# A change to a kernel

A Trainium2 kernel in raw Bass. Each change is traced through the code before it is run; then its result is given, and at the end why.

## The inputs

From the reference program:

~~~python
D_MODEL = 1024
BATCH = 1
SEQ = 256
DEPTH = 2
N_MIXERS = 2
D_FF = 2816
NORM_EPS = 1e-6
N_NORMS = 6
MACARON_WEIGHT = 0.5
GLA_HEADS = 4
GLA_DK = D_MODEL // 2
GLA_DV = D_MODEL
GLA_HK = GLA_DK // GLA_HEADS
GLA_HV = GLA_DV // GLA_HEADS
GLA_RANK = 16
GLA_GATE_NORMALIZER = 16.0
GLA_CHUNK = 64
GLA_IN = 2 * GLA_DK + 2 * GLA_DV + GLA_RANK
SSD_EXPAND = 2
SSD_DI = SSD_EXPAND * D_MODEL
SSD_HEADDIM = 64
SSD_HEADS = SSD_DI // SSD_HEADDIM
SSD_STATE = 128
SSD_GROUPS = 8
SSD_HPG = SSD_HEADS // SSD_GROUPS
SSD_CONV = 4
SSD_CHUNK = 64
SSD_CONV_DIM = SSD_DI + 2 * SSD_GROUPS * SSD_STATE
SSD_IN = SSD_DI + SSD_CONV_DIM + SSD_HEADS
kernel_name = 'hybrid_gla_ssd_macaron_sandwich'
_drawn_inputs = setup_inputs
def setup_inputs(seed: int = 0) -> dict:
    key = jax.random.key(seed)
    ks = jax.random.split(key, 20)
    f32 = jnp.float32
    n_gla = (DEPTH + 1) // 2
    n_ssd = DEPTH // 2
    def nrm(k, shape, scale):
        return jax.random.normal(k, shape, f32) * scale
    x = nrm(ks[0], (BATCH, SEQ, D_MODEL), 1.0)
    ffn_w_gate = nrm(ks[1], (DEPTH, 2, D_MODEL, D_FF), D_MODEL ** -0.5)
    ffn_w_up = nrm(ks[2], (DEPTH, 2, D_MODEL, D_FF), D_MODEL ** -0.5)
    ffn_w_down = nrm(ks[3], (DEPTH, 2, D_FF, D_MODEL), D_FF ** -0.5)
    norm_gain = 1.0 + nrm(ks[4], (DEPTH, N_NORMS, D_MODEL), 0.05)
    gla_w_in = nrm(ks[5], (n_gla, D_MODEL, GLA_IN), D_MODEL ** -0.5)
    gla_w_gk2 = nrm(ks[6], (n_gla, GLA_RANK, GLA_DK), GLA_RANK ** -0.5)
    gla_b_gk = nrm(ks[7], (n_gla, GLA_DK), 0.1)
    gla_norm = 1.0 + nrm(ks[8], (n_gla, GLA_DV), 0.05)
    gla_w_out = nrm(ks[9], (n_gla, GLA_DV, D_MODEL), GLA_DV ** -0.5)
    ssd_w_in = nrm(ks[10], (n_ssd, D_MODEL, SSD_IN), D_MODEL ** -0.5)
    ssd_conv_w = nrm(ks[11], (n_ssd, SSD_CONV, SSD_CONV_DIM), SSD_CONV ** -0.5)
    ssd_conv_b = nrm(ks[12], (n_ssd, SSD_CONV_DIM), 0.05)
    dt0 = jnp.exp(jax.random.uniform(ks[13], (n_ssd, SSD_HEADS), f32, math.log(1e-3), math.log(0.1)))
    ssd_dt_bias = dt0 + jnp.log(-jnp.expm1(-dt0))
    ssd_A_log = jnp.log(jax.random.uniform(ks[14], (n_ssd, SSD_HEADS), f32, 1.0, 16.0))
    ssd_D = 1.0 + nrm(ks[15], (n_ssd, SSD_HEADS), 0.1)
    ssd_norm = 1.0 + nrm(ks[16], (n_ssd, SSD_DI), 0.05)
    ssd_w_out = nrm(ks[17], (n_ssd, SSD_DI, D_MODEL), SSD_DI ** -0.5)
    return {'x': x, 'ffn_w_gate': ffn_w_gate, 'ffn_w_up': ffn_w_up, 'ffn_w_down': ffn_w_down,
            'norm_gain': norm_gain, 'gla_w_in': gla_w_in, 'gla_w_gk2': gla_w_gk2, 'gla_b_gk': gla_b_gk,
            'gla_norm': gla_norm, 'gla_w_out': gla_w_out, 'ssd_w_in': ssd_w_in, 'ssd_conv_w': ssd_conv_w,
            'ssd_conv_b': ssd_conv_b, 'ssd_dt_bias': ssd_dt_bias, 'ssd_A_log': ssd_A_log, 'ssd_D': ssd_D,
            'ssd_norm': ssd_norm, 'ssd_w_out': ssd_w_out}
def setup_inputs(seed=0):
    import zlib
    import numpy as np
    out = dict(_drawn_inputs(seed))
    spreads = {}
    factors = {}
    for name, (base, spread) in spreads.items():
        noise = np.random.default_rng([zlib.crc32(name.encode()), seed]).standard_normal(out[name].shape)
        drawn = base * np.exp(spread * noise) if base else spread * noise
        out[name] = __import__('jax').numpy.asarray(drawn.astype(out[name].dtype))
    for name, factor in factors.items():
        out[name] = (out[name] * factor).astype(out[name].dtype)
    return out
~~~

## The kernel

This version passes the check below. Parts that the changes do not touch are left out, as marked.

~~~python
from contextlib import ExitStack
import concourse.bass as bass
from concourse import mybir
ALU = mybir.AluOpType
ACT = mybir.ActivationFunctionType
F32 = mybir.dt.float32
F32R = mybir.dt.float32r
I32 = mybir.dt.int32
P = 128
T = 256
NT = T // P
D = 1024
KD = D // P
D_FF = 2816
UW = 256
# ... lines 16 to 18 left out
CH = 64
HPG = 4
HD = 64
GLA_H = 4
GLA_RANK = 16
SSD_G = 8
SSD_H = 32
# ... lines 26 to 38 stand in the diff
def uses_in(kind, slot):
    if kind == "ffn":
        return (0, 0, NF - NF // 2, NF // 2)[slot]
    first = (-1, -1, 0, 0)[slot] if kind in PAIRED else 0
# ... lines 43 to 75 left out
class Links:
    def __init__(self, eng, sem):
        self.eng, self.sem, self.base, self.k = eng, sem, 0, 0
    def __call__(self, ins):
        self.start(ins)
        self.wait()
    def start(self, ins):
        self.k += 1
        ins.then_inc(self.sem, 1)
    def wait(self):
        self.eng.wait_ge(self.sem, self.base + self.k)
    def body(self, i, start, per):
        self.before = self.base + self.k
        self.base, self.k = i * per + (self.before - start * per), 0
    def after(self, n, per):
        assert self.k == per, (self.k, per)
        self.base, self.k = self.before + n * per, 0
def trunk(nc, x, ffn_w_gate, ffn_w_up, ffn_w_down, norm_gain, gla_w_in, gla_w_gk2, gla_b_gk,
          gla_norm, gla_w_out, ssd_w_in, ssd_conv_w, ssd_conv_b, ssd_dt_bias, ssd_A_log, ssd_D,
          ssd_norm, ssd_w_out, out):
    with ExitStack() as ctx:
        def sb(name, shape, dt=F32):
            return ctx.enter_context(nc.sbuf_tensor(name, shape, dt))
        def sem(name):
            return ctx.enter_context(nc.semaphore(name))
        raw = sb("raw", [P, 4, UNIT])
        ws = sb("ws", [P, 4, 2, UNIT], F32R)
# ... lines 103 to 109 stand in the diff
        feat = sb("feat", [P, 4, CONV - 1 + T])
        ca = sb("ca", [P, 4, T])
        fm = sb("fm", [P, 4, T])
# ... lines 113 to 119 stand in the diff
        yn = sb("yn", [P, NT, 256])
        dtw = sb("dtw", [P, KD, SSD_H])
# ... lines 122 to 129 stand in the diff
        xtok = scr[:, 0, 0:512].rearrange("p (t n) -> p t n", t=NT)
        st = scr[:, 0, 512:1280].rearrange("p (c n) -> p c n", c=3)
        bcb = scr[:, 0, 1280:1664]
        prow = zs[:, 0, 0:2 * P].rearrange("p (a n) -> p a n", a=2)
        lrw = exps[:, 0:KD * GLA_RANK].rearrange("p (k n) -> p k n", k=KD)
# ... lines 135 to 140 stand in the diff
        sm = sb("sm", [P, 48])
        ps = ctx.enter_context(nc.psum_tensor("ps", [P, 8, 512], F32))
        grow = zf[0:12 * KD, 0, 0:P]
        JUNK = scr[:, 1, 0:D]
        NORMED = scr[:, 0, :].rearrange("p (t d) -> p t d", t=NT)
        EPS_COL = {1.0: sm[:, 30:31], 0.5: sm[:, 31:32]}
        DUMMY = sm[:, 29:30]
        SS = [[sm[:, 2 * t + n:2 * t + n + 1] for n in range(2)] for t in range(NT)]
        SP, E0, ROOT, ROOTP, ME0, MH, RPOST, TMP, MHP, RPRE, TMPP = (
# ... lines 150 to 157 stand in the diff
        hi_done = [sem(f"hi_done{s}") for s in range(4)]
        lo_done = [sem(f"lo_done{s}") for s in range(4)]
# ... lines 160 to 179 left out
        r_row, lr_scaled, r_squared = sem("r_row"), sem("lr_scaled"), sem("r_squared")
# ... lines 181 to 187 stand in the diff
        e_mm, e_out, w_done = sem("e_mm"), sem("e_out"), sem("w_done")
        upd_mm, state_done = sem("upd_mm"), sem("state_done")
        in_mm, off_mm = sem("in_mm"), sem("off_mm")
        y_done, y_sq, y_out, yn_done = sem("y_done"), sem("y_sq"), sem("y_out"), sem("yn_done")
# ... lines 192 to 197 left out
        def _(sp):
            def at(value):
                return value if isinstance(value, int) else sp.snap(value)
            def cols(w, col, n=UW):
                return w.rearrange("(k p) n -> p k n", p=P)[:, :, bass.ds(col, n)]
            def load_cols(slot, w, col, count):
                dst = raw[:, slot, :].rearrange("p (k n) -> p k n", k=KD)
# ... lines 205 to 207 left out
                for h in (1, 0):
                    ks = slice(h * KD // 2, (h + 1) * KD // 2)
                    sp.dma_start(dst[:, ks, :], src[:, ks, :]).then_inc(loaded[slot], 16)
            def load_two(slot, w, col0, col1, count):
                dst = raw[:, slot, :].rearrange("p (k c n) -> p k c n", k=KD, c=2)
# ... lines 213 to 217 left out
            def load_rows(slot, w, row, count):
                dst = raw[:, slot, :].rearrange("p (j n) -> p j n", j=2)
# ... lines 220 to 224 left out
            def quarter(w, slot, q):
                dst = raw[:, slot, :].rearrange("p (k n) -> p k n", k=KD)
# ... lines 227 to 331 left out
        def _(pool):
            step = Links(pool, consts)
            step(pool.memset(ident[:, :], 0.0))
            step(pool.affine_select(out=ident[:, :], in_=ident[:, :], compare_op=ALU.not_equal, fill=1.0, base=0,
                                    pattern=[[-1, P]], channel_multiplier=1))
# ... lines 337 to 343 left out
            rows = "(t c) -> t c"
            for dst, src in (
# ... lines 346 to 355 left out
                    (dtw[:, :, :], ssd_w_in[0].rearrange("(k p) n -> p k n", p=P)[:, :, 6144:6144 + SSD_H])):
                pool.dma_start(dst, src).then_inc(params_in, 16)
# ... lines 358 to 371 stand in the diff
                if not scan:
                    return
                G = groups_before("ssd")
                hs = bass.ds((g - 1) * HPG, HPG)
                def heads(ap, n):
                    return ap.rearrange("p t (h o) -> p t h o", o=1).broadcast_to([P, n, HPG, HD])
# ... lines 378 to 384 stand in the diff
                if not (isinstance(g, int) and g == 1):
                    pool.wait_ge(y_out, 2 * (g - 1 + G))
                for t in range(NT):
                    pool.tensor_tensor(out=by_head(dx)[:, t], in0=by_head(xtok)[:, t],
                                       in1=hb[:, 1, hs].rearrange("p (h o) -> p h o", o=1).broadcast_to([P, HPG, HD]),
                                       op=ALU.mult).then_inc(tok_mul, 1)
            for b in range(NPH):
                if b > 0:
# ... lines 393 to 407 stand in the diff
            def hi(slot, count):
# ... lines 409 to 411 left out
                act.activation(ws[:, slot, 0, :], raw[:, slot, :], ACT.Copy).then_inc(hi_done[slot], 1)
            def tiles_out(slot, count, banks, outs, done, scales=(1.0, 1.0)):
                for c in range(2):
                    act.wait_ge(tile_mm[slot], count * 2 + c + 1)
                    act.activation(outs[c], ps[:, banks + c, 0:T], ACT.Copy, scale=scales[c]).then_inc(done, 1)
            def post_square(b, t, n):
                if n == 0:
                    act.wait_ge(y_half, NT * (b - 1) + t + 1)
                else:
                    act.wait_ge(tile_mm[SLOT_P3], 2 * used_before(b, SLOT_P3) - 1 + t)
                act.activation(JUNK[:, n * 512:(n + 1) * 512], ps[:, 2 * t + n, :], ACT.Square,
                               accum_out=SS[t][n]).then_inc(sq_post, 1)
                if n == 0:
                    w = weight_of(b - 1)
                    act.wait_ge(sq_post, 4 * (b - 1) + 2 * t + 1)
                    act.activation(E0[t], SS[t][0], ACT.Identity, scale=1.0 / (D * w ** 2),
                                   bias=EPS_COL[w]).then_inc(sq_eps, 1)
# ... lines 429 to 563 left out
            def gla_start(ph, n0):
                unit = gate_units_before(ph)
                def pair_out(t):
                    act.wait_ge(gu_mm, unit * 2 + t + 1)
                    act.wait_ge(r_done, NT * ph + t + 1)
                    act.activation(zf[:, t, :], ps[:, t, 0:UW], ACT.Copy, scale=RPRE[t]).then_inc(p2_out, 1)
                    act.wait_ge(r_squared, 1)
                    act.activation(vs[:, t, :], ps[:, t, UW:2 * UW], ACT.Copy, scale=R2[:, t:t + 1]).then_inc(p3_out, 1)
# ... lines 572 to 574 left out
                act.activation(lrT, ps[0:GLA_RANK, C, 0:T], ACT.Copy).then_inc(small_out, 1)
# ... lines 576 to 580 left out
                act.activation(et, et, ACT.Exp, scale=-1.0).then_inc(gla_act, 1)
                tiles_out(SLOT_P3, n0[SLOT_P3], 2, [ca[:, c, :] for c in range(2)], p1_out)
                act.wait_ge(gla_act, 1)
                act.activation(et, et, ACT.Ln, bias=1.0).then_inc(gla_act, 1)
# ... lines 585 to 587 left out
                act.activation(exps[:, 2048:3072], b16, ACT.Exp, scale=nrm).then_inc(gla_act, 1)
                act.activation(edl[:, 0, 0:16], b16.rearrange("p (n i) -> p n i", i=CH)[:, :, CH - 1], ACT.Exp,
                               scale=nrm).then_inc(gla_act, 1)
                act.wait_ge(gla_dve, 4)
                act.activation(exps[:, 0:1024], dm, ACT.Exp, scale=nrm).then_inc(gla_act, 1)
# ... lines 593 to 598 stand in the diff
                act.activation(dtT, ps[0:SSD_H, C, 0:T], ACT.Copy).then_inc(small_out, 1)
# ... lines 600 to 618 stand in the diff
                    tile = c if c < 2 else 8 * c
                    act.activation(fm[:, c, :], ca[:, c, :], ACT.Silu, bias=pcol[:, 1, tile:tile + 1]).then_inc(feat_done, 1)
                tiles_out(SLOT_P3, n0[SLOT_P3], C, [zf[:, t, :] for t in range(2)], p3_out)
            def mixer(ph, kind, n):
# ... lines 623 to 626 left out
                def body(g, proj, scan, outp):
                    if not scan and not outp:
                        return
                    first = isinstance(g, int) and g == 1
                    if scan:
                        if not first:
                            if ssd:
                                act.wait_ge(y_done, g - 1)
                            else:
                                act.wait_ge(y_out, 2 * (g - 1 + G))
                        act.wait_ge(p3_out if ssd else p2_out, 2 * (g - 1 + G) + 2)
# ... lines 638 to 651 left out
                    if scan:
                        act.wait_ge(tok_T, g - 1 + G + 1)
                        if ssd:
                            if not first:
                                act.wait_ge(tok_mul, 4 * (g - 1))
                            act.activation(xtok[:, :, :].rearrange("p t n -> p (t n)"), ps[:, E, :],
                                           ACT.Copy).then_inc(tok_out, 1)
                        else:
                            act.activation(xw[:, :, 0:P], ps[:, E, 0:2 * P].rearrange("p (t n) -> p t n", t=2),
                                           ACT.Copy).then_inc(tok_out, 1)
# ... lines 662 to 666 left out
                    if scan and ssd:
                        act.wait_ge(e_mm, g - 1 + G + 1)
                        act.activation(bcb[:, :], ps[:, C, 0:384], ACT.Copy).then_inc(e_out, 1)
                    if scan and not proj:
                        transposed(A)
                    if isinstance(g, int) and g == n - 1:
                        for q in range(NQ):
                            gate_up_hi(gate_units_before(ph + 1), q, ph + 1)
# ... lines 675 to 680 stand in the diff
                        act.activation(fm[:, c, :], ca[:, c, :], ACT.Silu,
                                       bias=pcol[:, 1, bass.ds(tile, 1)]).then_inc(feat_done, 1)
# ... lines 683 to 689 left out
                    if scan:
                        act.wait_ge(off_mm, g - 1 + G + 1)
# ... lines 692 to 718 left out
        def _(dve):
# ... lines 720 to 938 left out
            def convolution(g, c0):
                for k in range(CONV):
                    for j in range(2):
# ... lines 942 to 944 left out
                        if k == 0:
                            ins = dve.tensor_scalar(ca[:, c, :], src, tap, None, ALU.mult)
                        else:
                            dve.wait_ge(conv_step, 16 * g + (4 * c0 + 2 * k + j - 1))
                            ins = dve.scalar_tensor_tensor(out=ca[:, c, :], in0=src, scalar=tap, in1=ca[:, c, :],
                                                           op0=ALU.mult, op1=ALU.add)
                        ins.then_inc(conv_step, 1)
            def ssd_start(n0):
# ... lines 953 to 958 left out
                dve.scalar_tensor_tensor(out=v[TB], in0=v[TA], scalar=-1.0, in1=v[TA], op0=ALU.mult, op1=ALU.max).then_inc(ssd_dve, 1)
                e, den, s, s2, q = v[TB], v[DT], v[CS], v[CSL], v[WST]
                dve.wait_ge(ssd_act, 2)
# ... lines 962 to 968 left out
                step(dve.scalar_tensor_tensor(out=q, in0=q, scalar=1.0, in1=s, op0=ALU.add, op1=ALU.mult))
                step(dve.tensor_scalar(v[TA], v[TA], 0.0, None, ALU.max))
                step(dve.scalar_tensor_tensor(out=v[DT], in0=q, scalar=2.0, in1=v[TA], op0=ALU.mult, op1=ALU.add))
                dve.scalar_tensor_tensor(out=v[DA], in0=v[DT], scalar=-1.0, in1=over_t(hb[:, 0, :]), op0=ALU.mult,
# ... lines 973 to 997 stand in the diff
                lo(SLOT_P2, n0[SLOT_P2] + 1)
            def mixer(ph, kind, n):
                G = groups_before(kind)
# ... lines 1001 to 1003 left out
                def by_head(ap):
                    return ap.rearrange("p (h d) -> p h d", h=HPG)
                def heads(ap, rows=P):
                    return ap.rearrange("p (h d) -> p h d", d=1).broadcast_to([rows, HPG, HD])
                def body(g, proj, scan, outp):
                    if not scan and not outp:
                        return
                    first = isinstance(g, int) and g == 1
                    c0 = g * 2 + 2 * G
                    def transposed(bank):
                        par = 0 if scan else 1
                        for j in range(2):
                            dve.wait_ge(yT_hi, 2 * (g - 2 + G) + 2)
                            dve.scalar_tensor_tensor(out=hT[:, par, j, 1, :], in0=ps[:, bank, j * T:(j + 1) * T],
                                                     scalar=pcol[:, 1, bass.ds(2 * g + (gain0 - 4 + j), 1)],
                                                     in1=hT[:, par, j, 0, :].bitcast(F32), op0=ALU.mult,
                                                     op1=ALU.subtract).then_inc(yT_lo, 1)
                    if outp and (proj or not scan):
                        transposed(C)
                    if proj:
                        if ssd:
                            dve.wait_ge(p1_out, c0 + 2)
                            dve.wait_ge(feat_done, 4 * (g + G))
# ... lines 1027 to 1046 stand in the diff
                    if isinstance(g, int) and g == n - 1:
                        for q in range(2):
                            gate_up_lo(gate_units_before(ph + 1), q)
                    elif proj:
# ... lines 1051 to 1071 stand in the diff
                            convolution(g, 2)
                        else:
                            decayed(g, c0, (1, 3, 0))
                    if scan:
                        if not first:
                            dve.wait_ge(yT_mm, g - 1 + G)
                        if ssd:
                            dve.wait_ge(tok_mul, 4 * g)
                            dve.wait_ge(in_mm, g)
                            y_all = yn[:, :, :].rearrange("p t n -> p (t n)")
# ... lines 1082 to 1096 stand in the diff
                            dve.wait_ge(zs_done, g - 1 + G + 1)
                            for t in range(NT):
                                dve.wait_ge(y_sq, 2 * (g - 1 + G) + t + 1)
                                dve.tensor_tensor(yn[:, t, :], ps[:, A + t, 0:256], zs[:, t, :], ALU.mult).then_inc(y_out, 1)
# ... lines 1101 to 1109 left out
                    if scan:
# ... lines 1111 to 1122 left out
                        for t in range(NT):
                            dve.tensor_scalar(yn[:, t, :], yn[:, t, :], y[:, t:t + 1], None, ALU.mult).then_inc(yn_done, 1)
# ... lines 1125 to 1136 left out
            dve.wait_ge(consts, CONST_EPS)
            boundary(0)
            dve.wait_ge(consts, CONST_ALL)
            for ph, (kind, layer, which) in enumerate(PHASES):
                if kind == "ffn":
                    ffn(ph)
                elif kind == "gla":
                    gla_start(ph, first_use(ph))
                    dve.wait_ge(gla_act, 7)
# ... lines 1146 to 1152 stand in the diff
        def _(pe):
            def gate_up(k, t, bank):
                for a, b in ((0, 0), (0, 1), (1, 0)):
                    mm = pe.matmul(ps[:, bank + t, :].rearrange("p (s n) -> p s n", s=2), xT[:, k, a, t * P:(t + 1) * P],
# ... lines 1157 to 1166 left out
            def down_half(slot, par, t, n, first=False, last=False):
                for j in range(2):
                    for a, b in ((0, 0), (0, 1), (1, 0)):
                        off = j * D + n * 512
                        mm = pe.matmul(ps[:, 2 * t + n, :], hT[:, par, j, a, t * P:(t + 1) * P], ws[:, slot, b, off:off + 512],
                                       start=(first and j + a + b == 0), stop=(last and j == 1 and a == 1),
                                       skip_group_check=True)
# ... lines 1174 to 1217 left out
            def split(slot, count):
                pe.wait_ge(lo_done[slot], count + 1)
# ... lines 1220 to 1331 left out
            def ssd_start(ph, n0):
# ... lines 1333 to 1338 left out
                for t in range(NT):
                    mm = pe.transpose(ps[:, E, t * SSD_H:(t + 1) * SSD_H], dtT[:, t * P:(t + 1) * P], ident[0:SSD_H, 0:SSD_H])
                mm.then_inc(dt_T, 1)
                split(SLOT_P1, n0[SLOT_P1])
                feature_tiles(SLOT_P1, A)
# ... lines 1344 to 1377 stand in the diff
                ssd = kind == "ssd"
                def body(g, proj, scan, outp):
                    if not scan and not outp:
                        return
                    first = isinstance(g, int) and g == 1
                    last = not proj and not scan
                    c0 = g * 2 + 2 * G
                    if proj:
                        split(SLOT_P1, g + n0[SLOT_P1])
                        if scan and not first:
                            pe.wait_ge(y_out, c0 - 2)
                        if scan:
                            pe.wait_ge(p2_out, c0)
# ... lines 1391 to 1432 left out
                    if scan:
                        if outp and proj:
# ... lines 1435 to 1447 stand in the diff
                        add_output(g - 2)
# ... lines 1449 to 1454 left out
                    if scan:
# ... lines 1456 to 1458 left out
                        if not ssd:
                            pe.wait_ge(w_done, 2 * (g - 1 + G) + 2)
                        if ssd:
# ... lines 1462 to 1474 stand in the diff
                            pe.wait_ge(yT_lo, 2 * (g - 2 + G) + 2)
# ... lines 1476 to 1504 stand in the diff
                zeros = zr[:, :].rearrange("p (o n) -> p o n", o=1).broadcast_to([P, 4, P])
                for _ in range(count):
                    pe.matmul(ps[:, 0, :].rearrange("p (o n) -> p o n", o=4), zr[:, :], zeros, start=True, stop=True,
                              skip_group_check=True)
            pe.wait_ge(consts, CONST_IDENT + 1)
            warm(5)
            pe.wait_ge(grow_in, 16)
            pe.transpose(ps[:, 3, 0:12 * KD], grow, ident[0:12 * KD, 0:12 * KD]).then_inc(gains_T, 1)
# ... lines 1513 to 1529 left out
def kernel(**inputs):
# ... lines 1531 to 1537 stand in the diff
        arrays[f"in_{name}"] = a
        args.append(nc.dram_tensor(f"in_{name}", a.shape, mybir.dt.from_np(a.dtype), kind="ExternalInput").ap())
    args.append(nc.dram_tensor("out_y", (1, T, D), F32, kind="ExternalOutput").ap())
# ... lines 1541 to 1543 left out
~~~

## The check

Each version is built for the chip and then run in the instruction-level simulator with its race detector on. The run must end, and the outputs must be finite and agree with the reference within bounds. A version can fail by a data race, a semaphore race, a deadlock, NaN or inf, wrong values, a read of memory that it has not written, or a refusal by the build. The simulator fills memory that was never written with NaN and refuses most reads of bytes that still belong to an earlier tile. The race detector takes semaphore waits and drains, with what follows from them, as order. Queue order serves between TensorE's matmuls and transposes, except in the row-tile case below; on another engine it does not order a compute instruction's write after an earlier compute instruction's read, whatever the distance. It also counts as data races, when nothing orders them, two engines on one PSUM bank and 32-partition quadrant, reads included; two matmuls from different row tiles of one tiling mode into one bank and quadrant; and two Pool instructions in which different Q7 cores both read or both write the same 16 partitions, the cores being counted from each operand's start partition. A wait on an engine's compute instruction covers its earlier compute instructions. Most reads of SBUF or PSUM bytes last written under another tensor's name are refused, padding included.

## Change 1, to the kernel above

~~~diff
--- before.py
+++ after.py
@@ -26,13 +26,16 @@
 DI = 2048
 CONV = 4
 MAGIC = float(0x5F3759DF)
+NEVER = -1.0e30
 SLOT_P1, SLOT_P2, SLOT_P3, SLOT_O = 0, 1, 2, 3
 SLOT_DOWN = 2, 3
 NQ = 4
 QW = UNIT // NQ
-CONST_IDENT, CONST_EPS, CONST_ALL = 2, 5, 18
+CONST_IDENT, CONST_EPS, CONST_ALL = 2, 5, 12
 SSD_WEIGHTS = 4
-SSD_STEPS, GLA_STEPS = 19, 15
+SSD_STEPS, GLA_STEPS = 15, 15
+DECAYS_FIRST = 4
+GROUP_COLS = HPG * T
 PHASES = [("ffn", 0, 0), ("gla", 0, 0), ("ffn", 0, 1), ("ffn", 1, 0), ("ssd", 0, 0), ("ffn", 1, 1)]
 NPH = len(PHASES)
 PAIRED = ("gla",)
@@ -103,7 +106,7 @@
         xres = sb("xres", [P, NT, D])
         xT = sb("xT", [P, KD, 2, T], F32R)
         hT = sb("hT", [P, 2, 2, 2, T], F32R)
-        exps = sb("exps", [P, 4096])
+        exps = sb("exps", [P, SSD_G * GROUP_COLS])
         scr = sb("scr", [P, 2, 2048])
         gpost = sb("gpost", [P, D])
         gcol = sb("gcol", [P, 12 * KD])
@@ -113,7 +116,7 @@
         xdt = sb("xdt", [P, NT, 256])
         xw = sb("xw", [P, NT, 256])
         dx = sb("dx", [P, NT, 256])
-        wm = sb("wm", [P, NT, HPG, CH])
+        wm = sb("wm", [P, NT, HPG, P])
         zf = sb("zf", [P, NT, 256])
         zs = sb("zs", [P, NT, 256])
         vs = sb("vs", [P, NT, 256])
@@ -122,8 +125,7 @@
         sw = sb("sw", [P, KD, 2, SSD_H], F32R)
         ident = sb("ident", [P, P])
         tri = sb("tri", [P, P])
-        blk = sb("blk", [P, P])
-        half = sb("half", [P, 2, P])
+        ones = sb("ones", [P, P])
         mask = sb("mask", [P, CH])
         zr = sb("zr", [P, P], F32R)
         pcol = sb("pcol", [P, 2, P])
@@ -135,6 +137,8 @@
         wgk = xdt[0:GLA_RANK, :, :].rearrange("p t n -> p (t n)")
         lrT = dx[0:GLA_RANK, 0, :]
         dtT = xw[0:SSD_H, 0, :]
+        csT = dx[0:SSD_H, 0, :]
+        cs_rows = nc.dram_tensor("cs_rows", (SSD_H, T), F32, kind="Internal").ap()
         hb = sb("hb", [P, 3, SSD_H])
         dtv = sb("dtv", [P, 8, NT, SSD_H])
         edl = sb("edl", [P, 4, SSD_H])
@@ -150,8 +154,8 @@
             [sm[:, o + t:o + t + 1] for t in range(NT)] for o in (4, 6, 10, 12, 32, 34, 36, 38, 40, 42, 44))
         R, R2 = sm[:, 42:44], sm[:, 46:48]
         GAINED = scr[:, 1, D:2 * D], scr[:, 0, D:2 * D]
-        R_ROWS = scr[:, 0, :], exps[:, 2048:4096]
         DT, DA, CS, CSL, WST, CDEC, TA, TB = range(8)
+        NEG = DA
         A, B, C, E = 4, 5, 6, 7
         GG0, GS0, GB0 = 32, 40, 56
         loaded = [sem(f"loaded{s}") for s in range(4)]
@@ -181,7 +185,9 @@
         small_hi, small_lo, small_mm, small_out, dt_T = (sem(n) for n in (
             "small_hi", "small_lo", "small_mm", "small_out", "dt_T"))
         gla_mm, gla_dve, gla_act = sem("gla_mm"), sem("gla_dve"), sem("gla_act")
-        ssd_mm, ssd_dve, ssd_act, ssd_r = sem("ssd_mm"), sem("ssd_dve"), sem("ssd_act"), sem("ssd_r")
+        ssd_mm, ssd_dve, ssd_act = sem("ssd_mm"), sem("ssd_dve"), sem("ssd_act")
+        cs_copied, cs_stored, cs_causal, decay_done = (sem(n) for n in ("cs_copied", "cs_stored", "cs_causal", "decay_done"))
+        cs_loaded = [sem(f"cs_loaded{g}") for g in range(SSD_G)]
         p1_out, p2_out, p3_out = sem("p1_out"), sem("p2_out"), sem("p3_out")
         conv_step, feat_done = sem("conv_step"), sem("feat_done")
         tok_T, tok_out, tok_mul = sem("tok_T"), sem("tok_out"), sem("tok_mul")
@@ -358,14 +364,10 @@
             step(pool.memset(tri[:, :], 1.0))
             step(pool.affine_select(out=tri[:, :], in_=tri[:, :], compare_op=ALU.is_ge, fill=0.0, base=0,
                                     pattern=[[1, P]], channel_multiplier=-1))
-            step(pool.memset(tri[0:CH, CH:P], 0.0))
-            step(pool.memset(blk[:, :], 0.0))
-            step(pool.memset(half[:, :, :], 0.0))
+            step(pool.memset(ones[:, :], 1.0))
             for c in range(2):
                 r = slice(c * CH, (c + 1) * CH)
                 step(pool.tensor_copy(mask[r, :], tri[r, r]))
-                step(pool.memset(blk[r, r], 1.0))
-                step(pool.memset(half[r, c, :], 1.0))
             step(pool.memset(feat[:, :, 0:CONV - 1], 0.0))
             assert step.k == CONST_ALL
             def side_products(g, proj, scan, outp):
@@ -378,7 +380,8 @@
                 def by_head(buf):
                     return buf[:, :, :].rearrange("p t (h d) -> p t h d", h=HPG)
                 pool.wait_ge(tok_out, g - 1 + G + 1)
-                pool.tensor_tensor(out=by_head(xw), in0=by_head(xtok), in1=heads(dtv[:, WST, :, hs], NT),
+                pool.tensor_tensor(out=by_head(xw)[:, 0], in0=by_head(xtok)[:, 0],
+                                   in1=dtv[:, WST, 0, hs].rearrange("p (h o) -> p h o", o=1).broadcast_to([P, HPG, HD]),
                                    op=ALU.mult).then_inc(tok_mul, 1)
                 pool.tensor_tensor(out=by_head(xdt), in0=by_head(xtok), in1=heads(dtv[:, DT, :, hs], NT),
                                    op=ALU.mult).then_inc(tok_mul, 1)
@@ -393,15 +396,17 @@
                     pool.wait_ge(post_read, 4 * b)
                     pool.dma_start(gpost[:, :], gain_row(2 * b + 1)).then_inc(gpost_in, 16)
                 if PHASES[b][0] == "ssd":
-                    pool.wait_ge(ssd_dve, 2)
-                    for t in range(NT):
-                        pool.tensor_tensor(
-                            out=R_ROWS[t].rearrange("p (h i) -> p h i", i=CH),
-                            in0=dtv[:, DA, t, :].rearrange("p (h i) -> p h i", i=1).broadcast_to([P, SSD_H, CH]),
-                            in1=mask[:, :].rearrange("p (h i) -> p h i", h=1).broadcast_to([P, SSD_H, CH]),
-                            op=ALU.mult).then_inc(ssd_r, 1)
+                    pool.wait_ge(cs_stored, 16)
+                    for g in range(SSD_G):
+                        rows = cs_rows[g * HPG:(g + 1) * HPG, :].rearrange("(o h) t -> o h t", o=1).broadcast_to([P, HPG, T])
+                        cols = exps[:, g * GROUP_COLS:(g + 1) * GROUP_COLS].rearrange("p (h t) -> p h t", h=HPG)
+                        pool.dma_start(cols, rows).then_inc(cs_loaded[g], 16)
+                    for g in range(SSD_G):
+                        cols = exps[:, g * GROUP_COLS:(g + 1) * GROUP_COLS].rearrange("p (h i) -> p h i", i=P)
+                        pool.wait_ge(cs_loaded[g], 16)
+                        pool.affine_select(out=cols, in_=cols, compare_op=ALU.is_ge, fill=NEVER, base=0,
+                                           pattern=[[0, HPG * NT], [1, P]], channel_multiplier=-1).then_inc(cs_causal, 1)
                     pool.wait_ge(ssd_dve, SSD_WEIGHTS)
-                    pool.wait_ge(ssd_mm, 5)
                     pipeline(pool, SSD_G, side_products)
         @block.scalar
         def _(act):
@@ -593,6 +598,14 @@
                 act.activation(exps[:, 1024:2048], dm, ACT.Exp, scale=-nrm).then_inc(gla_act, 1)
                 act.wait_ge(gla_dve, 5)
                 act.activation(exps[:, 3072:4096], de, ACT.Exp, scale=nrm).then_inc(gla_act, 1)
+            def decays(g):
+                act.wait_ge(cs_causal, g + 1)
+                for h in range(HPG):
+                    for t in range(NT):
+                        o = g * GROUP_COLS + h * T + t * P
+                        ins = act.activation(exps[:, o:o + P], exps[:, o:o + P], ACT.Exp,
+                                             bias=dtv[:, NEG, t, g * HPG + h:g * HPG + h + 1])
+                ins.then_inc(decay_done, 1)
             def ssd_start(n0):
                 act.activation(hb[:, 0, :], hb[:, 0, :], ACT.Exp).then_inc(ssd_act, 1)
                 act.wait_ge(small_mm, 2)
@@ -600,19 +613,20 @@
                 act.wait_ge(ssd_dve, 1)
                 act.activation(dtv[:, TB, :, :], dtv[:, TB, :, :], ACT.Exp, scale=-1.0).then_inc(ssd_act, 1)
                 tiles_out(SLOT_P1, n0[SLOT_P1], A, [feat[:, c, CONV - 1:] for c in range(2)], p1_out)
+                act.wait_ge(ssd_mm, 1)
+                act.activation(csT, ps[0:SSD_H, E, 0:T], ACT.Copy).then_inc(cs_copied, 1)
+                act.wait_ge(cs_copied, 1)
+                act.dma_start(cs_rows, csT).then_inc(cs_stored, 16)
                 hi(SLOT_P3, n0[SLOT_P3])
                 act.wait_ge(ssd_dve, 3)
-                act.activation(dtv[:, CDEC, :, :], dtv[:, CS, :, :], ACT.Exp).then_inc(ssd_act, 1)
-                act.activation(dtv[:, TB, :, :], dtv[:, TA, :, :], ACT.Exp).then_inc(ssd_act, 1)
-                act.activation(edl[:, :, :], edl[:, :, :], ACT.Exp).then_inc(ssd_act, 1)
+                act.activation(dtv[:, CDEC, 1, :], dtv[:, CS, 1, :], ACT.Exp).then_inc(ssd_act, 1)
+                act.activation(dtv[:, TB, 0, :], dtv[:, TA, 0, :], ACT.Exp).then_inc(ssd_act, 1)
                 tiles_out(SLOT_P2, n0[SLOT_P2], A, [feat[:, 2 + c, CONV - 1:] for c in range(2)], p2_out)
-                for k in range(4):
-                    act.wait_ge(ssd_dve, SSD_WEIGHTS + k + 1)
-                    act.activation(exps[:, k * 1024:(k + 1) * 1024], scr[:, 1, (k % 2) * 1024:(k % 2 + 1) * 1024],
-                                   ACT.Exp).then_inc(ssd_act, 1)
-                    if k == 0:
+                for g in range(DECAYS_FIRST):
+                    decays(g)
+                    if g == 0:
                         hi(SLOT_P1, n0[SLOT_P1] + 1)
-                    if k == 3:
+                    if g == 2:
                         hi(SLOT_P2, n0[SLOT_P2] + 1)
                 for c in range(4):
                     act.wait_ge(conv_step, 16 if c > 1 else 8)
@@ -675,6 +689,9 @@
                     elif proj:
                         hi(SLOT_P1, g + n0[SLOT_P1] + 1)
                         hi(SLOT_P2, g + n0[SLOT_P2] + 1)
+                    if ssd and first:
+                        for late in range(DECAYS_FIRST, SSD_G):
+                            decays(late)
                     def feature(c):
                         act.wait_ge(conv_step, 16 * g + (16 if c > 1 else 8))
                         tile = 2 * g + c if c < 2 else g + 8 * c
@@ -973,25 +990,14 @@
                                          op1=ALU.mult).then_inc(ssd_dve, 1)
                 lo(SLOT_P3, n0[SLOT_P3])
                 dve.wait_ge(ssd_mm, 1)
-                step(dve.tensor_copy(dtv[:, CS:CSL + 1, :, :].rearrange("p a t h -> p (a t h)"), ps[:, C, 0:128]))
-                step(dve.tensor_copy(edl[:, :, :].rearrange("p c h -> p (c h)"), ps[:, C, 128:256]))
-                dve.tensor_tensor(v[TA], v[CSL], v[CS], ALU.subtract).then_inc(ssd_dve, 1)
+                step(dve.tensor_copy(dtv[:, CS:CSL + 1, :, :].rearrange("p a t h -> p (a t h)")[:, 0:96], ps[:, C, 0:96]))
+                step(dve.tensor_scalar(v[NEG], v[CS], -1.0, None, ALU.mult))
+                dve.tensor_tensor(dtv[:, TA, 0, :], dtv[:, CSL, 0, :], dtv[:, CS, 0, :], ALU.subtract).then_inc(ssd_dve, 1)
                 G = groups_before("ssd")
                 dve.wait_ge(p1_out, 2 * G + 2)
                 convolution(0, 0)
-                dve.wait_ge(ssd_act, 5)
-                dve.tensor_tensor(v[WST], v[TB], v[DT], ALU.mult).then_inc(ssd_dve, 1)
-                for k in range(4):
-                    t, h = k // 2, k % 2
-                    seg = scr[:, 1, h * 1024:(h + 1) * 1024].rearrange("p (h i) -> p h i", i=CH)
-                    bank = A if h else C
-                    dve.wait_ge(ssd_mm, 2 + k)
-                    if t:
-                        dve.wait_ge(ssd_act, 6 + h)
-                    step(dve.tensor_tensor(seg, ps[:, bank:bank + 2, :].rearrange("p b (h i) -> p (b h) i", i=CH),
-                                           dtv[:, CS, t, h * 16:(h + 1) * 16].rearrange("p (h i) -> p h i", i=1).broadcast_to([P, 16, CH]),
-                                           ALU.subtract))
-                    dve.tensor_scalar(seg, seg, 0.0, None, ALU.min).then_inc(ssd_dve, 1)
+                dve.wait_ge(ssd_act, 4)
+                dve.tensor_tensor(dtv[:, WST, 0, :], dtv[:, TB, 0, :], dtv[:, DT, 0, :], ALU.mult).then_inc(ssd_dve, 1)
                 lo(SLOT_P1, n0[SLOT_P1] + 1)
                 dve.wait_ge(p2_out, 2 * G + 2)
                 convolution(0, 2)
@@ -1027,20 +1033,21 @@
                             convolution(g, 0)
                         lo(SLOT_P3, g + n0[SLOT_P3])
                     if scan:
-                        mk = mask[:, :].rearrange("p (t i) -> p t i", t=1).broadcast_to([P, NT, CH])
                         if ssd:
                             dve.wait_ge(e_out, g)
-                            cb = bcb[:, 256:384].rearrange("p (t i) -> p t i", t=2)
-                            step(dve.tensor_tensor(cb, cb, mk, ALU.mult))
+                            cb = bcb[:, P:3 * P].rearrange("p (t i) -> p t i", t=2)
+                            dve.wait_ge(decay_done, g)
+                            decay = exps[:, bass.ds(g * GROUP_COLS - GROUP_COLS, GROUP_COLS)].rearrange("p (h t i) -> p h t i", h=HPG, t=NT)
                             for t in range(NT):
-                                dve.tensor_tensor(
-                                    wm[:, t, :, :],
-                                    exps[:, bass.ds(g * HPG * CH + (t * 2048 - HPG * CH), HPG * CH)].rearrange("p (h i) -> p h i", h=HPG),
-                                    cb[:, t, :].rearrange("p (h i) -> p h i", h=1).broadcast_to([P, HPG, CH]),
-                                    ALU.mult).then_inc(w_done, 1)
+                                dve.tensor_tensor(wm[:, t, :, :], decay[:, :, t, :],
+                                                  cb[:, t, :].rearrange("p (h i) -> p h i", h=1).broadcast_to([P, HPG, P]),
+                                                  ALU.mult).then_inc(w_done, 1)
+                            dve.wait_ge(upd_mm, 2 * G + g)
+                            dve.tensor_copy(st[:, 0, :], ps[:, E, 0:256]).then_inc(state_done, 1)
                         else:
+                            mk = mask[:, :].rearrange("p (t i) -> p t i", t=1).broadcast_to([P, NT, CH])
                             dve.wait_ge(e_mm, g - 1 + G + 1)
-                            dve.tensor_tensor(wm[:, :, 0, :], ps[:, C, 0:P].rearrange("p (t i) -> p t i", t=2), mk,
+                            dve.tensor_tensor(wm[:, :, 0, 0:CH], ps[:, C, 0:P].rearrange("p (t i) -> p t i", t=2), mk,
                                               ALU.mult).then_inc(w_done, 2)
                     if scan and not proj:
                         transposed(A)
@@ -1051,21 +1058,16 @@
                         lo(SLOT_P1, g + n0[SLOT_P1] + 1)
                     if scan:
                         bank = [(E, 0), (C, 0), (E, 256)]
-                        for c in range(3):
+                        for c in range(0 if ssd else 3):
                             dve.wait_ge(upd_mm, 2 * (g - 1 + G) + (1 if c == 0 else 2))
                             new = ps[:, bank[c][0], bank[c][1]:bank[c][1] + 256]
                             if c == 0:
                                 dve.tensor_copy(st[:, 0, :], new).then_inc(state_done, 1)
                                 continue
                             dve.wait_ge(state_done, 3 * (g - 1 + G) + c)
-                            if ssd:
-                                step(dve.tensor_tensor(by_head(st[:, c, :]), by_head(st[:, c - 1, :]),
-                                                       heads(edl[:, c, bass.ds((g - 1) * HPG, HPG)]), ALU.mult))
-                                dve.tensor_tensor(st[:, c, :], st[:, c, :], new, ALU.add).then_inc(state_done, 1)
-                            else:
-                                dve.scalar_tensor_tensor(out=st[:, c, :], in0=st[:, c - 1, :],
-                                                         scalar=edl[:, 0, bass.ds(4 * g + (c - 4), 1)], in1=new,
-                                                         op0=ALU.mult, op1=ALU.add).then_inc(state_done, 1)
+                            dve.scalar_tensor_tensor(out=st[:, c, :], in0=st[:, c - 1, :],
+                                                     scalar=edl[:, 0, bass.ds(4 * g + (c - 4), 1)], in1=new,
+                                                     op0=ALU.mult, op1=ALU.add).then_inc(state_done, 1)
                     if proj:
                         if ssd:
                             dve.wait_ge(p2_out, c0 + 2)
@@ -1082,15 +1084,10 @@
                             hs = bass.ds((g - 1) * HPG, HPG)
                             step(dve.tensor_tensor(y_all, ps[:, A, :], dx[:, :, :].rearrange("p t n -> p (t n)"), ALU.add))
                             dve.wait_ge(off_mm, g - 1 + G + 1)
-                            for t in range(NT):
-                                r = slice(CH, P) if t == 0 else slice(0, P)
-                                dve.tensor_tensor(by_head(vs[r, t, :]), by_head(ps[r, B, t * 256:(t + 1) * 256]),
-                                                  heads(dtv[r, CDEC, t, hs], r.stop - r.start), ALU.mult).then_inc(y_out, 1)
-                            for t in range(NT):
-                                r = slice(CH, P) if t == 0 else slice(0, P)
-                                dve.wait_ge(y_out, 2 * (g - 1 + G) + t + 1)
-                                step.start(dve.tensor_tensor(yn[r, t, :], yn[r, t, :], vs[r, t, :], ALU.add))
-                            step.wait()
+                            dve.tensor_tensor(by_head(vs[:, 1, :]), by_head(ps[:, B, 0:256]), heads(dtv[:, CDEC, 1, hs]),
+                                              ALU.mult).then_inc(y_out, 2)
+                            dve.wait_ge(y_out, 2 * (g - 1 + G) + 2)
+                            step(dve.tensor_tensor(yn[:, 1, :], yn[:, 1, :], vs[:, 1, :], ALU.add))
                             dve.wait_ge(zs_done, g - 1 + G + 1)
                             dve.tensor_tensor(y_all, y_all, zs[:, :, :].rearrange("p t n -> p (t n)"), ALU.mult).then_inc(y_done, 1)
                         else:
@@ -1146,7 +1143,6 @@
                     mixer(ph, kind, GLA_H)
                 else:
                     ssd_start(first_use(ph))
-                    dve.wait_ge(ssd_act, 9)
                     mixer(ph, kind, SSD_G)
                 boundary(ph + 1)
         @block.tensor
@@ -1344,34 +1340,18 @@
                 pe.wait_ge(consts, CONST_ALL)
                 pe.wait_ge(ssd_dve, 2)
                 for t in range(NT):
-                    rhs = dtv[:, DA, t, :]
-                    for o, lhs in ((0, tri[:, :]), (64, blk[:, :])):
-                        pe.matmul(ps[:, C, o + t * 32:o + (t + 1) * 32], lhs, rhs, start=True, stop=True, skip_group_check=True)
-                    for c in range(2):
-                        o = 128 + (2 * t + c) * 32
-                        mm = pe.matmul(ps[:, C, o:o + 32], half[:, c, :], rhs, start=True, stop=True, skip_group_check=True)
+                    pe.matmul(ps[0:SSD_H, E, t * P:(t + 1) * P], dtv[:, DA, t, :], tri[:, :], start=True, stop=True,
+                              skip_group_check=True)
+                for o, lhs, t in ((0, tri[:, :], 0), (32, tri[:, :], 1), (64, ones[:, :], 0)):
+                    mm = pe.matmul(ps[:, C, o:o + 32], lhs, dtv[:, DA, t, :], start=True, stop=True, skip_group_check=True)
                 mm.then_inc(ssd_mm, 1)
                 split(SLOT_P2, n0[SLOT_P2])
                 pe.wait_ge(p1_out, 2 * G + 2)
                 feature_tiles(SLOT_P2, A)
+                split(SLOT_P3, n0[SLOT_P3])
                 pe.wait_ge(ssd_dve, 3)
-                for k in range(4):
-                    t, h = k // 2, k % 2
-                    if h == 0:
-                        pe.wait_ge(ssd_r, t + 1)
-                    if k == 1:
-                        pe.wait_ge(p2_out, 2 * G + 2)
-                    if t:
-                        pe.wait_ge(ssd_dve, SSD_WEIGHTS + h + 1)
-                    for b in range(2):
-                        mm = pe.matmul(ps[:, (A if h else C) + b, :], blk[:, :],
-                                       R_ROWS[t][:, (2 * h + b) * 512:(2 * h + b + 1) * 512], start=True, stop=True,
-                                       skip_group_check=True)
-                    mm.then_inc(ssd_mm, 1)
-                split(SLOT_P3, n0[SLOT_P3])
-                pe.wait_ge(ssd_dve, SSD_WEIGHTS + 3)
+                pe.wait_ge(cs_copied, 1)
                 token_tiles(SLOT_P3, C)
-                pe.wait_ge(ssd_dve, SSD_WEIGHTS + 4)
             def mixer(ph, kind, n):
                 G = groups_before(kind)
                 n0 = first_use(ph)
@@ -1435,13 +1415,15 @@
                             pe.wait_ge(yT_lo, 2 * (g - 2 + G) + 2)
                         pe.wait_ge(feat_done, 4 * (g - 1 + G) + 4)
                         if ssd:
+                            pe.transpose(ps[:, C, 0:P], fm[:, 2, 0:P], ident[:, :])
                             for t in range(NT):
-                                pe.transpose(ps[:, C, t * P:(t + 1) * P], fm[:, 2, t * P:(t + 1) * P], ident[:, :])
-                        for c in range(4):
-                            i, o = slice(c * CH, (c + 1) * CH), (256 if ssd else 0) + (c // 2) * CH
-                            kv, q = (2, 3) if ssd else (1, 0)
+                                i = slice(t * P, (t + 1) * P)
+                                mm = pe.matmul(ps[:, C, P + t * P:2 * P + t * P], fm[:, 2, i], fm[:, 3, i], start=True,
+                                               stop=True, skip_group_check=True)
+                        for c in range(0 if ssd else 4):
+                            i, o = slice(c * CH, (c + 1) * CH), (c // 2) * CH
                             r = slice((c % 2) * CH, (c % 2 + 1) * CH)
-                            mm = pe.matmul(ps[r, C, o:o + CH], fm[:, kv, i], fm[:, q, i], start=True, stop=True,
+                            mm = pe.matmul(ps[r, C, o:o + CH], fm[:, 1, i], fm[:, 0, i], start=True, stop=True,
                                            skip_group_check=True)
                         mm.then_inc(e_mm, 1)
                     if outp and proj:
@@ -1462,13 +1444,14 @@
                             pe.wait_ge(tok_mul, 4 * (g - 1) + 2)
                         if proj:
                             pe.wait_ge(p2_out, c0 + 2)
-                        for c, (bank, o) in ((0, (E, 0)), (2, (E, 256)), (1, (C, 0))):
+                        if ssd:
+                            pe.matmul(ps[:, E, 0:256], bcb[:, 0:P], xw[:, 0, :], start=True, stop=True,
+                                      skip_group_check=True).then_inc(upd_mm, 1)
+                            pe.wait_ge(w_done, 2 * (g - 1 + G) + 2)
+                        for c, (bank, o) in () if ssd else ((0, (E, 0)), (2, (E, 256)), (1, (C, 0))):
                             r, t = slice((c % 2) * CH, (c % 2 + 1) * CH), c // 2
-                            keys = bcb[r, t * P:(t + 1) * P] if ssd else xw[r, t, 0:P]
-                            vals = xw[r, t, :] if ssd else vs[r, t, :]
-                            if ssd and c == 1:
-                                pe.wait_ge(w_done, 2 * (g - 1 + G) + 2)
-                            mm = pe.matmul(ps[:, bank, o:o + 256], keys, vals, start=True, stop=True, skip_group_check=True)
+                            mm = pe.matmul(ps[:, bank, o:o + 256], xw[r, t, 0:P], vs[r, t, :], start=True, stop=True,
+                                           skip_group_check=True)
                             if c:
                                 mm.then_inc(upd_mm, 1)
                         if not proj:
@@ -1476,29 +1459,30 @@
                         if ssd:
                             for t in range(NT):
                                 for h in range(HPG):
-                                    for c in range(2):
-                                        r, o = slice(c * CH, (c + 1) * CH), t * 256 + h * HD
-                                        mm = pe.matmul(ps[r, A, o:o + HD], wm[r, t, h, :], xdt[r, t, h * HD:(h + 1) * HD],
-                                                       start=True, stop=True, skip_group_check=True)
+                                    o = t * 256 + h * HD
+                                    mm = pe.matmul(ps[:, A, o:o + HD], wm[:, t, h, :], xdt[:, t, h * HD:(h + 1) * HD],
+                                                   start=True, stop=True, skip_group_check=True)
                             mm.then_inc(in_mm, 1)
+                            pe.wait_ge(state_done, 3 * G + g)
+                            pe.matmul(ps[:, B, 0:256], fm[:, 3, P:2 * P], st[:, 0, :], start=True, stop=True,
+                                      skip_group_check=True).then_inc(off_mm, 1)
                         else:
                             for c in range(4):
                                 r, t = slice((c % 2) * CH, (c % 2 + 1) * CH), c // 2
-                                pe.matmul(ps[r, A + t, 0:256], wm[r, t, 0, :], vs[r, t, :], start=True, stop=(c == 0),
+                                pe.matmul(ps[r, A + t, 0:256], wm[r, t, 0, 0:CH], vs[r, t, :], start=True, stop=(c == 0),
                                           skip_group_check=True)
-                        for c in range(1, 4):
-                            pe.wait_ge(state_done, 3 * (g - 1 + G) + c)
-                            r, t = slice((c % 2) * CH, (c % 2 + 1) * CH), c // 2
-                            dst = ps[r, B, t * 256:(t + 1) * 256] if ssd else ps[r, A + t, 0:256]
-                            mm = pe.matmul(dst, fm[:, 3 if ssd else 2, c * CH:(c + 1) * CH], st[:, c - 1, :], start=ssd,
-                                           stop=True, skip_group_check=True)
-                        mm.then_inc(off_mm, 1)
+                            for c in range(1, 4):
+                                pe.wait_ge(state_done, 3 * (g - 1 + G) + c)
+                                r, t = slice((c % 2) * CH, (c % 2 + 1) * CH), c // 2
+                                mm = pe.matmul(ps[r, A + t, 0:256], fm[:, 2, c * CH:(c + 1) * CH], st[:, c - 1, :], start=False,
+                                               stop=True, skip_group_check=True)
+                            mm.then_inc(off_mm, 1)
                     if scan and not proj:
                         add_output(n - 2, (0,))
                     if proj:
                         split(SLOT_P3, g + n0[SLOT_P3])
                         if scan:
-                            pe.wait_ge(state_done, 3 * (g - 1 + G) + 3)
+                            pe.wait_ge(state_done, 3 * G + g if ssd else 3 * (g - 1 + G) + 3)
                         token_tiles(SLOT_P3, C)
                 pipeline(pe, n, body)
             def warm(count):
@@ -1531,7 +1515,7 @@
     import numpy as np
     import concourse.bacc as bacc
     from concourse.bass_utils import run_bass_kernel_spmd
-    nc = bacc.Bacc("TRN2", target_bir_lowering=False, num_devices=1)
+    nc = bacc.Bacc("TRN2", target_bir_lowering=False, num_devices=1, dynamic_dma_scratch_size=4096)
     arrays, args = {}, []
     for name in _INS:
         a = np.ascontiguousarray(inputs[name])
~~~

### Trace

1. Hunks in order.
   - Constants: `CONST_ALL` 12, `SSD_STEPS` 15, and new `NEVER`, `DECAYS_FIRST`, `GROUP_COLS` = 1024.
   - Buffers: `exps` becomes [P, 8192] and `wm` [P,2,4,128]. `blk` and `half` go, `ones` comes. `csT` is a view of `dx`, `cs_rows` is in DRAM, and `NEG = DA`.
   - Semaphores: `ssd_r` goes. `cs_copied`, `cs_stored`, `cs_causal`, `decay_done` and `cs_loaded[8]` come.
   - Pool: new constants, `xw` for tile 0 only, eight broadcast DMAs and eight selects.
   - Scalar: the `csT` copy and store, `decays`, fewer `ssd_act`.
   - Vector: 96 columns of sums, `NEG`, `WST` tile 0, 128-wide `wm`, one state per group, an off-chunk term for tile 1 only.
   - PE: cumulative sums in both layouts, 128-token scores, one update, full-height products.
   - Build: DMA scratch 4096.

2. Space. `dst` views `raw` as k=8, n=UW=256, so `UNIT` is 2048. Bytes per partition:
   - `raw` 32768, `ws` 65536, `xres` 8192, `xT` 16384, `hT` 8192, `exps` 32768 and `scr` 16384 give 180224.
   - `gpost` 4096, `gcol` 384, `feat` 4144, `ca` and `fm` 8192, `xdt`/`xw`/`dx` 6144 and `wm` 4096 give 207280.
   - `zf`/`zs`/`vs`/`yn` 8192, `dtw` 1024, `sw` 2048, `ident`/`tri`/`ones` 1536, `mask` 256, `zr` 512, `pcol` 1024, `hb` 384, `dtv` 2048, `edl` 512 and `sm` 192 give 225008.
   - The Trainium skill's SBUF page gives 224 KiB active, less the DMA scratch: 229376 − 4096 = 225280. It fits with 272 bytes over. Padding `feat` costs 16; small builder constants are unseen. Narrow, but nothing printed exceeds it.

3. Pool constants. The old 18 lose the `tri` memset, `blk`, `half` and 2×2 in the loop, and gain `ones`: 18−3−4+1 = 12. `tri` is now fully triangular, and `mask` copies only its diagonal blocks, which are unchanged. Whether hidden GLA lines read `tri` is not printed; the GLA sums appear feature-major (`b16`, chunks along the free dimension).

4. Links count. The scan body drops the `cb` step, two state steps and one of two `yn` adds: 19−4 = 15. `ssd_start` loses four steps too, but `body` absorbs those through `before`.

5. Sums. `ssd_mm` 1 follows all five matmuls.
   - `ps[0:32, E, t*128..]` = DAᵀ·tri gives cumulative rows per head.
   - C columns 0, 32 and 64 give CS t0, CS t1 and CSL t0, matching the flattened `dtv[:, CS:CSL+1]` [0:96].
   - Does `NEG` overwrite `DA` while PE reads it? Vector waits `ssd_mm` 1, and all five are done.
   - Bank E held the dt transposes. Vector's `ssd_dve` 2 comes after reading them and PE waits for it.
   - Scalar reads E and Vector reads C, different banks. PE rewrites C and E in `token_tiles` only after `ssd_dve` 3 and `cs_copied` 1.

6. Row round trip.
   - Scalar writes `csT`, waits `cs_copied`, and its DMA increments `cs_stored` by 16. Pool waits 16 before reading DRAM, so the write has landed.
   - A DRAM source may repeat, so the step-0 partition dim is legal. Each load has its own semaphore.
   - Pool later writes `dx` at g=1, after `cs_stored`, so the store's read is finished.
   - The smaller scratch ring could matter. Each load is at most 128×4 runs; the largest printed Pool load, `dtw`, has 128×8. The skill does not give a per-DMA limit for 4096 bytes; nothing shows an overflow.

7. Decays. In `exps`, p is the source token j and columns are (h, t, i). Pattern `[[0, 8],[1, P]]` with multiplier −1 keeps i ≥ j. The bias is −CS_j at head g*4+h, so exp(cs_i − cs_j) ≤ 1, and NEVER gives 0. `NEG` is complete by `ssd_dve` 3, for which Scalar waited. `decay_done` reaches 4 in start and 8 in the g=1 body. Vector waits for g: 1 at g=1, 8 at g=8. The late decays sit after `e_out`, so Vector at g=1 is not blocked; Pool does all eight selects without needing Vector beyond step 5.

8. `ssd_act`: 1, 2, then CDEC 3 and TB 4; Vector waits 4. `ssd_dve`: 1, 2, 3, then WST 4 = `SSD_WEIGHTS`. The removed `ssd_act` 9 wait covered the old exps and is replaced by `decay_done`. PE's removed waits on 5 to 8 protected segment reads of A, B, C and E, which no longer exist. Body g=1 still waits `p2_out` c0 before A is reused.

9. Group counters with G=4. GLA leaves `upd_mm` 8 and `state_done` 12. SSD group g makes 8+g and 12+g, equal to `2*G+g` and `3*G+g`. Three visible waits use them; hidden lines cannot be counted.

10. Could moving Vector's `upd_mm` wait ahead of `lo(SLOT_P1, ...)` and `transposed(A)` make a cycle? PE's update waits `tok_mul` (Pool) and `p2_out` c0+2 (Scalar, from P2 weights already split in the previous body). `w_done` is now after the update on PE, and Vector issues it before waiting. PE's `yT_lo` wait for the last trip stands after the update too. No cycle: Vector's later work is not required by the update in the printed lines.

11. Banks at g=1, g=4 and g=8.
    - E: Scalar's token copy precedes `tok_mul`, then the update, then Vector's copy, then `token_tiles` after `state_done`.
    - C: `bcb` is copied by Scalar, and `w_done` (behind `e_out`) gates the next writer.
    - A and B: `p2_out` c0+2 gates them. Vector reads A after `in_mm`, B after `off_mm`, and `y_out` += 2 comes after the A-reading step.

12. SBUF reuse. `wm` at g is written after `e_out` g, hence after `e_mm` g, after PE's products of g−1. `st` is rewritten after Vector waited for `off_mm` g−1. `xw` and `xdt` follow `tok_out`, behind `y_done` g−1.

13. Arithmetic. Scores [j,i] = B_j·C_i, and weights are zero for i<j. State = Bᵀ(x·dt·exp(CSL−CS)) over tile 0. Tile 1 adds exp(CS)·C·state; tile 0 begins from zero. Two 128-token chunks equal the reference recurrence. `bcb` columns 0:384 are all written before the copy. Unwritten `xw` tile 1 has no reader.

14. GLA: `wm[..., 0, 0:CH]` is written and read alike; its loops keep order, flags and counts.

15. Weighing. The riskiest new access is Pool's broadcast read of `cs_rows`, closed by `pool.wait_ge(cs_stored, 16)`; next is the reuse of bank E, closed by `pe.wait_ge(cs_copied, 1)` and the `state_done` wait. Remaining risk is the 272-byte margin, the small DMA ring and hidden users of `tri`. The forecast is that the version passes.

Verdict before the run: it passes the check (chance of passing: 77 in 100).

### Result

The version passed the check. It also gave the right result on a Trainium2 chip.

## Why change 1 passed

A near version failed with a semaphore race:

~~~text
SemaphoreRace: Activation (I-1780) waits for semaphore $173 cs_loaded >= 16, which can be met by Pool (I-680) (incremented it to 16) and also by Pool (I-684) (incremented it to 80): on hardware the wait may pass after either.
~~~

From that version to this one (the hunks that bear on the fault; 3 others are left out):

~~~diff
--- before.py
+++ after.py
@@ -186,5 +187,6 @@
         gla_mm, gla_dve, gla_act = sem("gla_mm"), sem("gla_dve"), sem("gla_act")
         ssd_mm, ssd_dve, ssd_act = sem("ssd_mm"), sem("ssd_dve"), sem("ssd_act")
-        cs_copied, cs_stored, cs_loaded, decay_done = (sem(n) for n in ("cs_copied", "cs_stored", "cs_loaded", "decay_done"))
+        cs_copied, cs_stored, cs_causal, decay_done = (sem(n) for n in ("cs_copied", "cs_stored", "cs_causal", "decay_done"))
+        cs_loaded = [sem(f"cs_loaded{g}") for g in range(SSD_G)]
         p1_out, p2_out, p3_out = sem("p1_out"), sem("p2_out"), sem("p3_out")
         conv_step, feat_done = sem("conv_step"), sem("feat_done")
@@ -399,5 +401,10 @@
                         rows = cs_rows[g * HPG:(g + 1) * HPG, :].rearrange("(o h) t -> o h t", o=1).broadcast_to([P, HPG, T])
                         cols = exps[:, g * GROUP_COLS:(g + 1) * GROUP_COLS].rearrange("p (h t) -> p h t", h=HPG)
-                        pool.dma_start(cols, rows).then_inc(cs_loaded, 16)
+                        pool.dma_start(cols, rows).then_inc(cs_loaded[g], 16)
+                    for g in range(SSD_G):
+                        cols = exps[:, g * GROUP_COLS:(g + 1) * GROUP_COLS].rearrange("p (h i) -> p h i", i=P)
+                        pool.wait_ge(cs_loaded[g], 16)
+                        pool.affine_select(out=cols, in_=cols, compare_op=ALU.is_ge, fill=NEVER, base=0,
+                                           pattern=[[0, HPG * NT], [1, P]], channel_multiplier=-1).then_inc(cs_causal, 1)
                     pool.wait_ge(ssd_dve, SSD_WEIGHTS)
                     pipeline(pool, SSD_G, side_products)
@@ -593,5 +600,5 @@
                 act.activation(exps[:, 3072:4096], de, ACT.Exp, scale=nrm).then_inc(gla_act, 1)
             def decays(g):
-                act.wait_ge(cs_loaded, 16 * (g + 1))
+                act.wait_ge(cs_causal, g + 1)
                 for h in range(HPG):
                     for t in range(NT):
~~~

The weakest place is the row broadcast into `exps`. Pool issues eight DMAs in succession, with no wait between them. Each one now increments its own semaphore, `.then_inc(cs_loaded[g], 16)`, and `pool.wait_ge(cs_loaded[g], 16)` stands before the select on that group's 1024 columns. A count of 16 can then come only from that load. In `decays` Scalar no longer waits on a DMA: `act.wait_ge(cs_causal, g + 1)` counts selects, which one engine issues in order.

The near version sent all eight loads to one `cs_loaded`, and Activation waited for `16 * (g + 1)`. The message says that its wait for 16 could be met by the increment to 16 and also by the one to 80, which is the fifth load's (5 × 16). The rule comes from the message, and the Trainium skill's DMA page gives the mechanism: up to 16 engines finish independently, so increments of several DMAs in flight can fill a count before the first has landed. Stale rows could then reach `ACT.Exp` on a chip; that is likely, not run.

The same edit added the causal select ahead of the exponential: with `fill=NEVER` the entries with i < j become zero after `ACT.Exp`. Against the kernel before change 1, this stands in for the multiply by `mk` (a view of `mask`) and the `ALU.min`; how the near version masked is not in the printed hunks. The message does not concern that part.

The trace in hindsight. The forecast was right. Step 6 decided it with "Each load has its own semaphore", though it did not say what a shared one would do, and step 15 ranked `cs_stored` as the riskiest access instead. Step 7 correctly closed the causal select and the `decay_done` counts.

Step 11 is false in part: for g=8 it says of A and B "`p2_out` c0+2 gates them". That wait stands under `if proj:`, and the last scan trip has no `proj`. There the printed gate is `pe.wait_ge(yT_lo, 2 * (g - 2 + G) + 2)`, after `transposed(A)`.

Steps 2, 3, 6 and 9 left doubts open on unseen lines or builder behaviour: the 272-byte margin (225280 − 225008, recounted), `tri` users, the 4096-byte ring, hidden counters. The simulator pass and the chip's right result settle them for this build.

To carry over. When a change issues several DMAs back to back and a consumer waits for them one by one, check that each load in flight has its own semaphore, or that every increment a wait does not count is ordered after that wait or after the increments it counts: otherwise a wait for 16·(g+1) on a shared one does not show that load g has landed.
